# A change to a kernel

A Trainium2 kernel in raw Bass. Each change is traced through the code before it is run; then its result is given, and at the end why.

## The inputs

From the reference program:

~~~python
D_MODEL = 1024
BATCH = 1
SEQ = 512
DEPTH = 1
CHUNK = 64
HEAD_DIM = 64
SWA_Q_HEADS = 8
SWA_KV_HEADS = 2
SWA_WINDOW = 128
WINDOW_CHUNKS = SWA_WINDOW // CHUNK
SWA_BLOCK = 128
FOX_HEADS = 4
SB_HEADS = 4
ATTN_BLOCK = 128
MIX_HEADS = SWA_Q_HEADS + FOX_HEADS + SB_HEADS
MIX_WIDTH = MIX_HEADS * HEAD_DIM
A_Q = SWA_Q_HEADS * HEAD_DIM
A_KV = SWA_KV_HEADS * HEAD_DIM
B_W = FOX_HEADS * HEAD_DIM
C_W = SB_HEADS * HEAD_DIM
IN_SPLITS = (A_Q, A_KV, A_KV, B_W, B_W, B_W, FOX_HEADS, C_W, C_W, C_W)
IN_WIDTH = A_Q + 2 * A_KV + 3 * B_W + FOX_HEADS + 3 * C_W
N_EXPERTS = 32
TOP_K = 4
D_EXPERT = D_MODEL
SWIGLU_LIMIT = 7.0
SWIGLU_ALPHA = 1.702
EXPERT_BLOCK = 256
EPS = 1e-5
kernel_name = "hybrid_chunk_causal_swa_fox_stickbreak_moe"
_drawn_inputs = setup_inputs
def setup_inputs(seed: int = 0) -> dict:
    key = jax.random.key(seed)
    ks = jax.random.split(key, 20)
    nrm = lambda k, shape, s: jax.random.normal(k, shape, jnp.float32) * s
    d = D_MODEL
    return {
        "x": nrm(ks[0], (BATCH, SEQ, d), 1.0),
        "c": nrm(ks[1], (BATCH, d), 1.0),
        "norm1_gain": 1.0 + nrm(ks[2], (DEPTH, d), 0.05),
        "norm2_gain": 1.0 + nrm(ks[3], (DEPTH, d), 0.05),
        "ada_w": nrm(ks[4], (DEPTH, d, 6 * d), 0.5 * d ** -0.5),
        "ada_b": nrm(ks[5], (DEPTH, 6 * d), 0.02),
        "w_in": nrm(ks[6], (DEPTH, d, IN_WIDTH), d ** -0.5),
        "attn_sinks": nrm(ks[7], (DEPTH, SWA_Q_HEADS), 1.0),
        "forget_bias": 1.0 + nrm(ks[8], (DEPTH, FOX_HEADS), 0.5),
        "mix_out_gain": 1.0 + nrm(ks[9], (DEPTH, MIX_WIDTH), 0.05),
        "w_out": nrm(ks[10], (DEPTH, MIX_WIDTH, d), MIX_WIDTH ** -0.5),
        "router_w": nrm(ks[11], (DEPTH, d, N_EXPERTS), d ** -0.5),
        "router_b": nrm(ks[12], (DEPTH, N_EXPERTS), 0.01),
        "expert_w_gate_up": nrm(ks[13], (DEPTH, N_EXPERTS, d, 2 * D_EXPERT), d ** -0.5),
        "expert_b_gate_up": nrm(ks[14], (DEPTH, N_EXPERTS, 2 * D_EXPERT), 0.02),
        "expert_w_down": nrm(ks[15], (DEPTH, N_EXPERTS, D_EXPERT, d), D_EXPERT ** -0.5),
        "expert_b_down": nrm(ks[16], (DEPTH, N_EXPERTS, d), 0.02),
        "final_gain": 1.0 + nrm(ks[17], (d,), 0.05),
    }
def setup_inputs(seed=0):
    import zlib
    import numpy as np
    out = dict(_drawn_inputs(seed))
    spreads = {}
    factors = {'attn_sinks': 64.0,
     'mix_out_gain': 2.738,
     'router_b': 12.698,
     'expert_b_gate_up': 8.0,
     'expert_b_down': 21.518}
    for name, (base, spread) in spreads.items():
        noise = np.random.default_rng([zlib.crc32(name.encode()), seed]).standard_normal(out[name].shape)
        drawn = base * np.exp(spread * noise) if base else spread * noise
        out[name] = __import__('jax').numpy.asarray(drawn.astype(out[name].dtype))
    for name, factor in factors.items():
        out[name] = (out[name] * factor).astype(out[name].dtype)
    return out
~~~

## The kernel

This version passes the check below. Parts that the changes do not touch are left out, as marked.

~~~python
from contextlib import ExitStack
import concourse.bass as bass
from concourse import mybir
F32 = mybir.dt.float32
F32R = mybir.dt.float32r
I32 = mybir.dt.int32
U32 = mybir.dt.uint32
ALU = mybir.AluOpType
ACT = mybir.ActivationFunctionType
AX = mybir.AxisListType
P = 128
SEQ, D = 512, 1024
NT, NK = SEQ // P, D // P
HD = 64
CW = 512
SWA_Q, SWA_KV, FOX, SB = 8, 2, 4, 4
HEADS = SWA_Q + FOX + SB
NE, TOPK = 32, 4
MAX_PASSES = NE + (SEQ * TOPK - NE) // P
NP_TAB = MAX_PASSES + 1
AB = 3
LIMIT, ALPHA, EPS = 7.0, 1.702, 1e-5
NEG = -1e30
QSCALE = HD ** -0.5
SLOTS = 6
KQ = 2
SPLITS = 8
GU_CHUNKS, DN_CHUNKS = 2 * D // CW, D // CW
CHUNKS = GU_CHUNKS + DN_CHUNKS
UPC = NK // KQ
UNITS = CHUNKS * UPC
POOL_Q = 1
USEMS = 8
UTURNS = UNITS // USEMS
LEAD = 2
C_QA, C_KA, C_VA = 0, 512, 640
C_QF, C_KF, C_VF, C_FL = 768, 1024, 1280, 1536
C_QS, C_KS, C_VS = 1540, 1796, 2052
KB = 1024
def build_program(nc, x, c, norm1_gain, norm2_gain, ada_w, ada_b, w_in, attn_sinks, forget_bias,
                  mix_out_gain, w_out, router_w, router_b, w_gu, b_gu, w_dn, b_dn, final_gain, out):
    ctx = ExitStack()
    with ctx:
        base = (nc.sbuf_base + 31) // 32 * 32
        def at(name, shape, dt, offset):
            return nc.alloc_sbuf_tensor_at(name, shape, dt, offset=base + offset)
        ring = at("ring", [P, SLOTS, NK, CW], F32, 0)
        cursor = [96 * KB]
        def small(name, shape, dt):
            size = 4
            for s in shape[1:]:
                size *= s
            t = at(name, shape, dt, cursor[0])
            cursor[0] += (size + 31) // 32 * 32
            return t
        ident = small("ident", [P, P], F32)
        ones = small("ones", [P, P], F32)
        tok_id = small("tok_id", [P, NT], F32)
        slot_iota = small("slot_iota", [P, P], F32)
        expert_of_row = small("expert_of_row", [P, P], F32)
        dest = small("dest", [P, NT, NE], F32)
# ... lines 62 to 64 left out
        iota_e = small("iota_e", [P, NE], F32)
        ybase = small("ybase", [P, NP_TAB], F32)
        ybase_i = small("ybase_i", [P, NP_TAB], I32)
        passes_i = small("passes_i", [P, 1], I32)
        my_slot = small("my_slot", [P, NT, TOPK], F32)
        my_slot_i = small("my_slot_i", [P, NT, TOPK], I32)
        gate = small("gate", [P, NT, TOPK], F32)
# ... lines 72 to 76 left out
        R1, R2, R3, R4 = R0 + 16 * KB, R0 + 32 * KB, R0 + 48 * KB, R0 + 86 * KB
        x_in = at("x_in", [P, NT, D], F32, R0)
        o = at("o", [P, NT, D], F32, R0)
        h2_row = at("h2_row", [P, NT, D], F32, R0)
# ... lines 81 to 87 left out
        h2T = at("h2T", [P, NK, SEQ], F32, R2)
# ... lines 89 to 99 left out
        resid = at("resid", [P, NT, D], F32, R3 + 16 * KB)
# ... lines 101 to 130 left out
        rw = at("rw", [P, NK, NE], F32, R3 + 32 * KB)
# ... lines 132 to 137 left out
        mask = at("mask", [P, NT, NE], F32, R3 + 36 * KB + 128)
        gates_e = at("gates_e", [P, NT, NE], F32, R3 + 36 * KB + 640)
        gsum = at("gsum", [P, NT, 2], F32, R3 + 37 * KB + 128)
        rest = R4
        hot_w = at("hot_w", [P, NT, TOPK, NE], F32, rest)
        count = at("count", [P, NE], F32, rest + 2 * KB)
        nblk = at("nblk", [P, 2, NE], F32, rest + 2 * KB + 128)
# ... lines 145 to 147 left out
        from_pass = at("from_pass", [P, NE], F32, rest + 2 * KB + 768)
        pcmp = at("pcmp", [P, NP_TAB, NE], F32, rest + 3 * KB + 256)
        gT = at("gT", [NE, NT, P], F32, rest + 9 * KB + 256)
        bdn = at("bdn", [NE, D], F32, rest + 12 * KB)
        mixt = at("mixt", [P, CW], F32, rest + 16 * KB)
        m = [R0]
        def moe(name, shape, dt):
            size = 4
            for s in shape[1:]:
                size *= s
            t = at(name, shape, dt, m[0])
            m[0] += size
            return t
        w_hi = moe("w_hi", [P, SPLITS, KQ, CW], F32R)
        w_lo = moe("w_lo", [P, SPLITS, KQ, CW], F32R)
        xT_hi = moe("xT_hi", [P, NK, P], F32R)
        xT_lo = moe("xT_lo", [P, NK, P], F32R)
        aT_hi = moe("aT_hi", [P, NK, P], F32R)
        aT_lo = moe("aT_lo", [P, NK, P], F32R)
        bgu = at("bgu", [P, CW], F32, m[0])
        glu = moe("glu", [P, 2, CW // 2], F32)
        lin = moe("lin", [P, 2, CW // 2], F32)
        sig = moe("sig", [P, 2, CW // 2], F32)
        prod = moe("prod", [P, 2, CW // 2], F32)
        act_out = moe("act_out", [P, 2, CW // 2], F32)
        y_row = moe("y_row", [P, D], F32)
        x_rows = moe("x_rows", [P, D], F32)
        bgu_hi = moe("bgu_hi", [P, CW], F32R)
        bgu_lo = moe("bgu_lo", [P, CW], F32R)
        pick = moe("pick", [P, NT, P], F32)
        ids = moe("ids", [P, 8], I32)
        warm = moe("warm", [P, 8], F32)
        pass_slots = moe("pass_slots", [P, P], F32)
        pick_e = moe("pick_e", [P, P], F32R)
        assert base + m[0] <= nc.sbuf_usable_end, (base + m[0], nc.sbuf_usable_end)
# ... lines 183 to 188 left out
        bank = [ctx.enter_context(nc.psum_tensor(f"bank{i}", [P, 512], F32)) for i in range(8)]
        y_dram = nc.dram_tensor("y_slots", [SEQ * TOPK + P, D], F32, kind="Internal").ap()
        h2_dram = nc.dram_tensor("h2_rows", [SEQ, D], F32, kind="Internal").ap()
        res_dram = nc.dram_tensor("residual", [NT, P, D], F32, kind="Internal").ap()
        mod_dram = nc.dram_tensor("mod_row_dram", [1, 4 * D], F32, kind="Internal").ap()
        def sem(name):
            return ctx.enter_context(nc.semaphore(name))
        ring_loaded = [sem(f"ring_loaded{i}") for i in range(SLOTS)]
        (consts, c_in, x_got, gain_got, mod1_bias, small_got, late_got, x_again, bdn_got, bgu_got) = (sem(n) for n in (
            "consts", "c_in", "x_got", "gain_got", "mod1_bias", "small_got", "late_got", "x_again", "bdn_got", "bgu_got"))
        dve_chain, act_chain = sem("dve_chain"), sem("act_chain")
# ... lines 200 to 211 left out
        hss_ready, hstd_ready, o_norm, ot_done, ot_read = (sem(n) for n in ("hss_ready", "hstd_ready", "o_norm", "ot_done", "ot_read"))
        mix_done, mix_read, x2_ready = sem("mix_done"), sem("mix_read"), sem("x2_ready")
        h2_ready, h2t_done, h2t_read, h2_stored = (sem(n) for n in ("h2_ready", "h2t_done", "h2t_read", "h2_stored"))
        router_done, gate_z, gate_e, gates_ready, mask_ready, rank_done, tables_ready = (sem(n) for n in (
            "router_done", "gate_z", "gate_e", "gates_ready", "mask_ready", "rank_done", "tables_ready"))
        gt_done, gt_read, gb_done, gb_read, resid_ready, res_stored, bgu_ready = (sem(n) for n in (
            "gt_done", "gt_read", "gb_done", "gb_read", "resid_ready", "res_stored", "bgu_ready"))
        split_hi = [sem(f"split_hi{i}") for i in range(USEMS)]
        split_lo = [sem(f"split_lo{i}") for i in range(USEMS)]
        unit_used = [sem(f"unit_used{i}") for i in range(USEMS)]
        pick_step, pick_ready, pick_e_ready = sem("pick_step"), sem("pick_ready"), sem("pick_e_ready")
        ids_done, ids_ready, x_rows_got, xt_done, xt_hi_ready, xt_lo_ready = (sem(n) for n in (
            "ids_done", "ids_ready", "x_rows_got", "xt_done", "xt_hi_ready", "xt_lo_ready"))
# ... lines 225 to 242 left out
        PROJ = [(0, "T", t * P, qaT[:, t, :], QSCALE) for t in range(4)]
# ... lines 244 to 259 left out
        def ada_chunk(i):
            return [(0, CW, ada_v[:, :, i * CW:(i + 1) * CW])]
        STREAM = [(ada_chunk(i), ada_done, i + 1) for i in range(4)]
# ... lines 263 to 286 left out
        def slot_of(ch):
            return (G0 + ch) % SLOTS
        ADA_STEPS = [(m, k) for m in range(len(ada2_chunk)) for k in range(NK)]
        PER_JOB = -(-len(ADA_STEPS) // (len(PROJ) - 1))
        def ada_chunks_over(j):
            return min((j + 1) * PER_JOB, len(ADA_STEPS)) // NK
        load0 = [loads[slot_of(ch)] + 1 for ch in range(CHUNKS)]
        def expert_chunk(e, ch):
            src, n = (w_gu, ch) if ch < GU_CHUNKS else (w_dn, ch - GU_CHUNKS)
            return src[0, bass.ds(e, 1)].rearrange("a (k p) n -> p (a k) n", p=P)[:, :, n * CW:(n + 1) * CW]
        ATT = [("swa", ch, 0) for ch in range(SEQ // HD)]
# ... lines 298 to 301 left out
        NU = len(ATT)
        N_CONST = 19
        def turns(eng, p):
            return [eng.snap(p * UTURNS + (i + 1)) for i in range(UTURNS + 1)]
# ... lines 306 to 337 left out
        def _(pool):
# ... lines 339 to 369 left out
                   allow_small_or_imprecise_dtypes=True).then_inc(consts, 1)
            g.iota(iota_p[:], [[1, NP_TAB]], base=0, channel_multiplier=0,
                   allow_small_or_imprecise_dtypes=True).then_inc(consts, 1)
            pool.wait_ge(tables_ready, 1)
            n_passes = pool.value_load(passes_i[0:1, 0:1], min_val=NE, max_val=MAX_PASSES)
            def fetch_tokens():
                g.indirect_dma_start(
                    out=x_rows[:], out_offset=None, in_=h2_dram, in_offset=bass.IndirectOffsetOnAxis(ap=ids[:, 0:1], axis=0),
                    bounds_check=SEQ - 1, oob_is_err=True).then_inc(x_rows_got, 16)
            def split_low(j):
                ch, q = divmod(j, UPC)
                g.tensor_tensor(w_lo[:, j % SPLITS], ring[:, slot_of(ch), KQ * q:KQ * q + KQ, :],
                                w_hi[:, j % SPLITS].bitcast(F32), ALU.subtract).then_inc(split_lo[j % USEMS], 1)
            pool.wait_ge(h2_stored, 16 * NT)
            pool.wait_ge(ids_ready, 1)
            fetch_tokens()
            for ch in range(LEAD):
                pool.wait_ge(split_hi[ch * UPC + POOL_Q], 1)
                split_low(ch * UPC + POOL_Q)
            with pool.Fori(0, n_passes) as p:
                p1, p2 = pool.snap(p + 1), pool.snap(p + 2)
                nth = [pool.snap(p * GU_CHUNKS + (ch + 1)) for ch in range(GU_CHUNKS)]
                turn = turns(pool, p)
# ... lines 393 to 417 left out
        def _(sc):
            a = nc.scalar
            chain = [0]
            def link(ins):
                chain[0] += 1
                ins.then_inc(act_chain, 1)
                sc.wait_ge(act_chain, chain[0])
# ... lines 425 to 461 left out
            def transposed(u):
                kind, n, _ = ATT[u]
                rows = HD if (kind, n) == ("swa", 0) else P
                cols = SEQ if kind == "swa" else (n + 1) * P
                sc.wait_ge(pt_done, u + 1)
                if u >= AB:
                    sc.wait_ge(pv_done, u - AB + 1)
                a.copy(probT[0:rows, u % AB, 0:cols], bank[3 + u % 2][0:rows, 0:cols]).then_inc(pt_read, 1)
            def outputs(u):
                kind, n, h = ATT[u]
                if kind == "swa" and n % 2 == 1:
                    sc.wait_ge(pv_done, u + 1)
                    a.copy(o[:, n // 2, 0:512], bank[5 + (n // 2) % 2][:]).then_inc(o_read_a, 1)
                if kind == "sb" and h == SB - 1:
                    sc.wait_ge(pv_done, u + 1)
                    a.copy(o[:, n, 768:1024], bank[7 - n % 2][:, 0:256]).then_inc(o_read_a, 1)
# ... lines 478 to 512 left out
            sc.dma_start(head_gain[:], mix_out_gain.rearrange("a (k p) -> p (a k)", p=P), allow_slow_non_contiguous=True).then_inc(late_got, 16)
            sc.dma_start(gain2[:], norm2_gain.broadcast_to([P, D])).then_inc(late_got, 16)
            sc.dma_start(resid[:], xv).then_inc(x_again, 16)
            sc.wait_ge(hss_ready, NT)
            a.activation(hss[:], hss[:], ACT.Sqrt).then_inc(hstd_ready, 1)
            def h2_out(n):
                sc.wait_ge(h2_ready, n + 1)
                sc.dma_start(h2_dram[n * P:(n + 1) * P, :], h2_row[:, n]).then_inc(h2_stored, 16)
                for half in range(2):
                    sc.wait_ge(h2t_done, 2 * n + half + 1)
                    a.copy(h2T[:, 4 * half:4 * half + 4, n * P:(n + 1) * P],
                           bank[4 + 2 * (n % 2) + half][:].rearrange("p (k t) -> p k t", k=4)).then_inc(h2t_read, 1)
# ... lines 525 to 531 left out
                if n >= 1:
                    h2_out(n - 1)
            h2_out(NT - 1)
            sc.dma_start(bdn[:], b_dn[0]).then_inc(bdn_got, 16)
            sc.wait_ge(gate_z, 1)
            a.activation(gate[:], gate[:], ACT.Exp).then_inc(gate_e, 1)
            sc.wait_ge(resid_ready, 2 * NT)
            sc.dma_start(res_dram.rearrange("n p d -> p n d"), resid[:]).then_inc(res_stored, 16)
            sc.wait_ge(h2_stored, 16 * NT)
            sc.wait_ge(res_stored, 16)
            for n in range(4):
                sc.dma_start(bgu[32 * n:32 * n + 32, :], b_gu[0, :, n * CW:(n + 1) * CW]).then_inc(bgu_got, 16)
            def split_high(j):
                ch, q = divmod(j, UPC)
                a.copy(w_hi[:, j % SPLITS], ring[:, slot_of(ch), KQ * q:KQ * q + KQ, :]).then_inc(split_hi[j % USEMS], 1)
            def tokens_high(value):
                sc.wait_ge(xt_done, value)
                a.copy(xT_hi[:, 0:4], bank[6][:].rearrange("p (k t) -> p k t", k=4))
                a.copy(xT_hi[:, 4:8], bank[7][:].rearrange("p (k t) -> p k t", k=4)).then_inc(xt_hi_ready, 1)
            def act_high(ch, p1, p2):
                sc.wait_ge(at_done[ch], p2 if ch >= 2 else p1)
                half = bank[4 + ch % 2][:, 0:256].rearrange("p (k t) -> p k t", k=2)
                a.copy(aT_hi[:, 2 * ch:2 * ch + 2], half).then_inc(at_hi_ready[ch], 1)
            n_passes = sc.value_load(passes_i[0:1, 0:1], min_val=NE, max_val=MAX_PASSES)
            sc.sem_inc(y_stored, 16)
            for hf in range(DN_CHUNKS):
                sc.sem_inc(y_ready[hf], 1)
            for j in range(LEAD * UPC):
                if j % UPC == 0:
                    sc.wait_ge(ring_loaded[slot_of(j // UPC)], 16 * load0[j // UPC])
                split_high(j)
            a.activation(warm[:], ident[:, 0:8], ACT.Sigmoid)
            tokens_high(1)
            with sc.Fori(0, n_passes) as p:
                p1, p2 = sc.snap(p + 1), sc.snap(p + 2)
                nth = [sc.snap(p * GU_CHUNKS + (ch + 1)) for ch in range(GU_CHUNKS)]
                turn = turns(sc, p)
# ... lines 569 to 618 left out
        def _(ve):
            v = nc.vector
            chain = [0]
            def link(ins):
                chain[0] += 1
                ins.then_inc(dve_chain, 1)
                ve.wait_ge(dve_chain, chain[0])
            def wide(ap, n, m):
                return ap.unsqueeze(2).broadcast_to([P, n, m])
# ... lines 628 to 671 left out
            def ada_row(m):
                ve.wait_ge(sum_done, m + 1)
                ve.wait_ge(bias_got[m % 2], 16 * (m // 2 + 1))
                v.tensor_tensor(mod_row[:, m % 2], bank[2 + m % 2][0:1, :], mod_row[:, m % 2], ALU.add).then_inc(row_ready, 1)
# ... lines 676 to 707 left out
            def swa_normalize(u):
                n, b = ATT[u][1], u % AB
                first = HD if n == 0 else 0
                ve.wait_ge(exp_ready, 5 * (u + 1))
                link(v.tensor_tensor(lrow[:, n, :], lrow[:, n, :], sinkd[:, n, :], ALU.add))
                link(v.reciprocal(lrow[:, n, :], lrow[:, n, :]))
                if u >= AB:
                    ve.wait_ge(pt_done, u - AB + 1)
                v.tensor_tensor(prob[:, b].rearrange("p (t j) -> p t j", t=4)[:, :, first:],
                                soft[:, b].rearrange("p (t j) -> p t j", t=4)[:, :, first:],
                                wide(lrow[:, n, :], 4, P - first), ALU.mult).then_inc(swa_ready, 1)
            def fox_outputs(u):
                kind, n, h = ATT[u]
                if kind == "fox" and h == FOX - 1:
                    ve.wait_ge(pv_done, u + 1)
                    link(v.reciprocal(lfox[:, n, :], lfox[:, n, :]))
                    v.tensor_tensor(o[:, n, 512:768].rearrange("p (h d) -> p h d", h=FOX),
                                    bank[7 - n % 2][:, 0:256].rearrange("p (h d) -> p h d", h=FOX),
                                    wide(lfox[:, n, :], FOX, HD), ALU.mult).then_inc(o_read_v, 1)
# ... lines 727 to 798 left out
                link(v.reciprocal(rstd[:, n:n + 1], rstd[:, n:n + 1]))
                link(v.scalar_tensor_tensor(h2_row[:, n], resid[:, n], rstd[:, n:n + 1], scale2, ALU.mult, ALU.mult))
                v.tensor_tensor(h2_row[:, n], h2_row[:, n], shift2, ALU.add).then_inc(h2_ready, 1)
            ve.wait_ge(router_done, 1)
            link(v.tensor_tensor(logit[:], bank[0][:, 0:NT * NE].rearrange("p (n e) -> p n e", n=NT),
                                 rb[:].unsqueeze(1).broadcast_to([P, NT, NE]), ALU.add))
            for n in range(NT):
# ... lines 806 to 830 left out
                                 bank[1][:, 0:NT * NE].rearrange("p (n e) -> p n e", n=NT), ALU.add))
            link(v.scalar_tensor_tensor(dest[:], dest[:], 1.0, mask[:], ALU.add, ALU.mult))
            link(v.tensor_scalar(dest[:], dest[:], -1.0, None, ALU.add))
            for n in range(NT):
                link(v.tensor_tensor(hot_w[:, n], hot[:, n], dest[:, n, :].unsqueeze(1).broadcast_to([P, TOPK, NE]), ALU.mult))
            link(v.tensor_reduce(my_slot[:], hot_w[:], AX.X, ALU.add))
            link(v.tensor_copy(my_slot_i[:], my_slot[:]))
            link(v.tensor_tensor(pcmp[:], pend[:].unsqueeze(1).broadcast_to([P, NP_TAB, NE]), wide(iota_p[:], NP_TAB, NE), ALU.is_le))
            link(v.tensor_reduce(etab[:], pcmp[:], AX.X, ALU.add))
            link(v.tensor_scalar(etab[:], etab[:], float(NE - 1), None, ALU.min))
# ... lines 841 to 845 left out
            link(v.scalar_tensor_tensor(ybase[:], iota_p[:], float(P), ybase[:], ALU.mult, ALU.add))
            link(v.tensor_copy(ybase_i[:], ybase[:]))
            v.tensor_copy(passes_i[:], pend[:, NE - 1:NE]).then_inc(tables_ready, 1)
            ve.wait_ge(gt_done, 1)
            v.tensor_copy(gT[:].rearrange("e n t -> e (n t)"), bank[3][0:NE, :]).then_inc(gt_read, 1)
            for n in range(NT):
                for half in range(2):
                    i = 2 * n + half
                    cs = slice(half * CW, (half + 1) * CW)
                    ve.wait_ge(gb_done, i + 1)
                    if i >= 1:
                        ve.wait_ge(resid_ready, i)
                    v.tensor_tensor(mixt[:], bank[4 + i % 4][:], gate2[:, cs], ALU.mult).then_inc(gb_read, 1)
                    ve.wait_ge(gb_read, i + 1)
                    v.tensor_tensor(resid[:, n, cs], resid[:, n, cs], mixt[:], ALU.add).then_inc(resid_ready, 1)
            def split_low(j):
                ch, q = divmod(j, UPC)
                v.tensor_tensor(w_lo[:, j % SPLITS], ring[:, slot_of(ch), KQ * q:KQ * q + KQ, :],
                                w_hi[:, j % SPLITS].bitcast(F32), ALU.subtract).then_inc(split_lo[j % USEMS], 1)
            def make_pick(dest_col):
                v.tensor_tensor(pick[:], pass_slots[:].unsqueeze(1).broadcast_to([P, NT, P]),
                                dest_col.broadcast_to([P, NT, P]), ALU.is_equal).then_inc(pick_ready, 1)
            def token_ids(value):
                ve.wait_ge(ids_done, value)
                v.tensor_copy(ids[:, 0:1], bank[7][:, 0:1]).then_inc(ids_ready, 1)
            def tokens_low(value):
                ve.wait_ge(xt_hi_ready, value)
                for half in range(2):
                    low = v.tensor_tensor(xT_lo[:, 4 * half:4 * half + 4], bank[6 + half][:].rearrange("p (k t) -> p k t", k=4),
                                          xT_hi[:, 4 * half:4 * half + 4].bitcast(F32), ALU.subtract)
                low.then_inc(xt_lo_ready, 1)
            def act_low(ch, p1):
                ve.wait_ge(at_hi_ready[ch], p1)
                half = bank[4 + ch % 2][:, 0:256].rearrange("p (k t) -> p k t", k=2)
                v.tensor_tensor(aT_lo[:, 2 * ch:2 * ch + 2], half, aT_hi[:, 2 * ch:2 * ch + 2].bitcast(F32),
                                ALU.subtract).then_inc(at_lo_ready[ch], 1)
# ... lines 882 to 887 left out
                ve.sem_inc(unit_used[i], 1)
            for ch in (2, 3):
                ve.sem_inc(at_lo_ready[ch], 1)
            ve.wait_ge(bgu_got, 64)
            odd = bgu[:].rearrange("p (f two) -> p f two", two=2)[:, :, 1]
            link(v.tensor_scalar(odd, odd, 1.0, None, ALU.add))
            link(v.tensor_copy(bgu_hi[:], bgu[:]))
            v.tensor_tensor(bgu_lo[:], bgu[:], bgu_hi[:].bitcast(F32), ALU.subtract).then_inc(bgu_ready, 1)
            ve.wait_ge(bgu_ready, 1)
            link(v.tensor_copy(pass_slots[:], slot_iota[:]))
            make_pick(dest[:, :, 0:1])
            token_ids(1)
            v.tensor_scalar(pick_e[:], expert_of_row[:], 0.0, None, ALU.is_equal).then_inc(pick_e_ready, 1)
            for j in range(LEAD * UPC):
                if j % UPC != POOL_Q:
                    ve.wait_ge(split_hi[j], 1)
                    split_low(j)
            tokens_low(1)
            with ve.Fori(0, n_passes) as p:
                p1, p2 = ve.snap(p + 1), ve.snap(p + 2)
                turn = turns(ve, p)
# ... lines 909 to 956 left out
        def _(pe):
            t = nc.tensor
            def ada(g, i):
                pe.wait_ge(ring_loaded[g % SLOTS], ring_value[g])
                for k in range(NK):
                    mm = t.matmul(bank[i % 2][:], c_rep[:, k, :], ring[:, g % SLOTS, k, :], start=(k == 0), stop=(k == NK - 1))
                mm.then_inc(ada_done, 1)
# ... lines 964 to 979 left out
            def ada_sum(m):
                pe.wait_ge(acc_ready, m + 1)
                if m >= 2:
                    pe.wait_ge(row_ready, m - 1)
                t.matmul(bank[2 + m % 2][0:1, :], ones[:, 0:1], ada_acc[:, m % 2], start=True, stop=True).then_inc(sum_done, 1)
# ... lines 985 to 1109 left out
                        kk = 4 * half + k
                        mm = t.transpose(bank[4 + 2 * (n % 2) + half][:, k * P:(k + 1) * P], o[:, n, kk * P:(kk + 1) * P], ident[:])
                    mm.then_inc(ot_done, 1)
            for n in range(NT):
                pe.wait_ge(ot_read, 2 * n + 2)
                for half in range(2):
                    g, i = OUT0 + half, 2 * n + half
                    pe.wait_ge(ring_loaded[g % SLOTS], ring_value[g])
# ... lines 1118 to 1120 left out
                        mm = t.matmul(bank[i % 4][:], oT[:, k, n * P:(n + 1) * P], ring[:, g % SLOTS, k, :],
                                      start=(k == 0), stop=(k == NK - 1))
                    mm.then_inc(mix_done, 1)
            pe.wait_ge(ot_read, 2 * NT)
            for n in range(NT):
                pe.wait_ge(h2_ready, n + 1)
                for half in range(2):
                    if n >= 2:
                        pe.wait_ge(h2t_read, 2 * (n - 2) + half + 1)
                    for k in range(4):
                        kk = 4 * half + k
                        mm = t.transpose(bank[4 + 2 * (n % 2) + half][:, k * P:(k + 1) * P], h2_row[:, n, kk * P:(kk + 1) * P], ident[:])
                    mm.then_inc(h2t_done, 1)
            pe.wait_ge(mix_read, 2 * NT)
            pe.wait_ge(h2t_read, 2 * NT)
            for n in range(NT):
                for k in range(NK):
                    mm = t.matmul(bank[0][:, n * NE:(n + 1) * NE], h2T[:, k, n * P:(n + 1) * P], rw[:, k, :],
                                  start=(k == 0), stop=(k == NK - 1))
            mm.then_inc(router_done, 1)
            pe.wait_ge(mask_ready, 1)
            for n in range(NT):
                for j in range(n + 1):
                    t.matmul(bank[1][:, n * NE:(n + 1) * NE], ones[:] if j < n else tri_strict[:], mask[:, j, :],
                             start=(j == 0), stop=(j == n))
            for n in range(NT):
                mm = t.matmul(bank[2][:, 0:NE], ones[:], mask[:, n, :], start=(n == 0), stop=(n == NT - 1))
            mm.then_inc(rank_done, 1)
            pe.wait_ge(gates_ready, 1)
            for n in range(NT):
                mm = t.transpose(bank[3][0:NE, n * P:(n + 1) * P], gates_e[:, n, :], ident[:])
            mm.then_inc(gt_done, 1)
            pe.wait_ge(gt_read, 1)
            pe.wait_ge(bdn_got, 16)
            for n in range(NT):
                for half in range(2):
                    i = 2 * n + half
                    if i >= 4:
                        pe.wait_ge(gb_read, i - 3)
                    t.matmul(bank[4 + i % 4][:], gT[:, n, :], bdn[:, half * CW:(half + 1) * CW], start=True, stop=True).then_inc(gb_done, 1)
            pe.wait_ge(gb_read, 2 * NT)
            def token_numbers():
                for n in range(NT):
                    mm = t.matmul(bank[7][:, 0:1], pick[:, n, :], tok_id[:, n:n + 1], start=(n == 0), stop=(n == NT - 1))
                mm.then_inc(ids_done, 1)
            def transpose_tokens():
                for k in range(NK):
                    mm = t.transpose(bank[6 + k // 4][:, (k % 4) * P:(k % 4 + 1) * P], x_rows[:, k * P:(k + 1) * P], ident[:])
                mm.then_inc(xt_done, 1)
            def unit(dst, hi, lo, j, turn, first):
                pe.wait_ge(split_lo[j % USEMS], turn[j // USEMS])
                ch, q = divmod(j, UPC)
                for kk in range(KQ):
                    k = KQ * q + kk
                    w1, w2 = w_hi[:, j % SPLITS, kk, :], w_lo[:, j % SPLITS, kk, :]
                    t.matmul(dst[:], hi[:, k, :], w1, start=(first and k == 0), stop=False)
                    t.matmul(dst[:], hi[:, k, :], w2, start=False, stop=False)
                    mm = t.matmul(dst[:], lo[:, k, :], w1, start=False, stop=(k == NK - 1))
                mm.then_inc(unit_used[j % USEMS], 1)
            def act_transpose(ch, value):
                pe.wait_ge(act_ready[ch], value)
                pe.wait_ge(at_lo_ready[(ch + 2) % 4], pass_value[0])
                for m in range(2):
                    mm = t.transpose(bank[4 + ch % 2][:, m * P:(m + 1) * P],
                                     act_out[:, ch % 2, m * P:(m + 1) * P], ident[:])
                mm.then_inc(at_done[ch], 1)
            n_passes = pe.value_load(passes_i[0:1, 0:1], min_val=NE, max_val=MAX_PASSES)
            for ch in (2, 3):
                pe.sem_inc(at_done[ch], 1)
            pe.wait_ge(pick_ready, 1)
            token_numbers()
            pe.wait_ge(ids_ready, 1)
            pe.wait_ge(x_rows_got, 16)
            transpose_tokens()
            pe.wait_ge(bgu_ready, 1)
            pass_value = [None]
            with pe.Fori(0, n_passes) as p:
                p1, p2 = pe.snap(p + 1), pe.snap(p + 2)
                turn = turns(pe, p)
# ... lines 1200 to 1203 left out
                for ch in range(GU_CHUNKS):
# ... lines 1205 to 1208 left out
                    t.matmul(dst[:], pick_e[rows, :], bgu_lo[rows, :], start=False, stop=False)
                    for q in range(UPC):
                        unit(dst, xT_hi, xT_lo, ch * UPC + q, turn, False)
                        if ch >= 1 and q == 1:
                            act_transpose(ch - 1, p2 if ch - 1 >= 2 else p1)
                        if ch == 0 and q == 3:
                            pe.wait_ge(pick_ready, p2)
# ... lines 1216 to 1228 left out
_INS = ['x', 'c', 'norm1_gain', 'norm2_gain', 'ada_w', 'ada_b', 'w_in', 'attn_sinks', 'forget_bias', 'mix_out_gain',
        'w_out', 'router_w', 'router_b', 'expert_w_gate_up', 'expert_b_gate_up', 'expert_w_down', 'expert_b_down',
        'final_gain']
def kernel(**inputs):
# ... lines 1233 to 1238 left out
    for name in _INS:
        a = _np.ascontiguousarray(inputs[name])
        arrays[f"in_{name}_dram"] = a
        args.append(nc.dram_tensor(f"in_{name}_dram", a.shape, _mybir.dt.from_np(a.dtype), kind="ExternalInput").ap())
    args.append(nc.dram_tensor("out_0_dram", (1, SEQ, D), _mybir.dt.float32, kind="ExternalOutput").ap())
# ... lines 1244 to 1247 left out
~~~

## The check

Each version is built for the chip and then run in the instruction-level simulator with its race detector on. The run must end, and the outputs must be finite and agree with the reference within bounds. A version can fail by a data race, a semaphore race, a deadlock, NaN or inf, wrong values, a read of memory that it has not written, or a refusal by the build. The simulator fills memory that was never written with NaN and refuses most reads of bytes that still belong to an earlier tile.

## Change 1, to the kernel above

~~~diff
--- before.py
+++ after.py
@@ -65,6 +65,7 @@
         iota_e = small("iota_e", [P, NE], F32)
         ybase = small("ybase", [P, NP_TAB], F32)
         ybase_i = small("ybase_i", [P, NP_TAB], I32)
+        warm = small("warm", [P, 8], F32)
         passes_i = small("passes_i", [P, 1], I32)
         my_slot = small("my_slot", [P, NT, TOPK], F32)
         my_slot_i = small("my_slot_i", [P, NT, TOPK], I32)
@@ -138,7 +139,7 @@
         mask = at("mask", [P, NT, NE], F32, R3 + 36 * KB + 128)
         gates_e = at("gates_e", [P, NT, NE], F32, R3 + 36 * KB + 640)
         gsum = at("gsum", [P, NT, 2], F32, R3 + 37 * KB + 128)
-        rest = R4
+        rest = R2
         hot_w = at("hot_w", [P, NT, TOPK, NE], F32, rest)
         count = at("count", [P, NE], F32, rest + 2 * KB)
         nblk = at("nblk", [P, 2, NE], F32, rest + 2 * KB + 128)
@@ -148,8 +149,9 @@
         from_pass = at("from_pass", [P, NE], F32, rest + 2 * KB + 768)
         pcmp = at("pcmp", [P, NP_TAB, NE], F32, rest + 3 * KB + 256)
         gT = at("gT", [NE, NT, P], F32, rest + 9 * KB + 256)
-        bdn = at("bdn", [NE, D], F32, rest + 12 * KB)
-        mixt = at("mixt", [P, CW], F32, rest + 16 * KB)
+        bdn = at("bdn", [NE, D], F32, R1 + 8 * KB)
+        bgu = at("bgu", [P, CW], F32, R1 + 12 * KB)
+        mixt = at("mixt", [P, CW], F32, R1 + 14 * KB)
         m = [R0]
         def moe(name, shape, dt):
             size = 4
@@ -160,23 +162,22 @@
             return t
         w_hi = moe("w_hi", [P, SPLITS, KQ, CW], F32R)
         w_lo = moe("w_lo", [P, SPLITS, KQ, CW], F32R)
-        xT_hi = moe("xT_hi", [P, NK, P], F32R)
-        xT_lo = moe("xT_lo", [P, NK, P], F32R)
         aT_hi = moe("aT_hi", [P, NK, P], F32R)
         aT_lo = moe("aT_lo", [P, NK, P], F32R)
-        bgu = at("bgu", [P, CW], F32, m[0])
         glu = moe("glu", [P, 2, CW // 2], F32)
         lin = moe("lin", [P, 2, CW // 2], F32)
         sig = moe("sig", [P, 2, CW // 2], F32)
         prod = moe("prod", [P, 2, CW // 2], F32)
         act_out = moe("act_out", [P, 2, CW // 2], F32)
         y_row = moe("y_row", [P, D], F32)
+        assert m[0] == R4, (m[0], R4)
         x_rows = moe("x_rows", [P, D], F32)
+        xT_hi = moe("xT_hi", [P, NK, P], F32R)
+        xT_lo = moe("xT_lo", [P, NK, P], F32R)
         bgu_hi = moe("bgu_hi", [P, CW], F32R)
         bgu_lo = moe("bgu_lo", [P, CW], F32R)
         pick = moe("pick", [P, NT, P], F32)
         ids = moe("ids", [P, 8], I32)
-        warm = moe("warm", [P, 8], F32)
         pass_slots = moe("pass_slots", [P, P], F32)
         pick_e = moe("pick_e", [P, P], F32R)
         assert base + m[0] <= nc.sbuf_usable_end, (base + m[0], nc.sbuf_usable_end)
@@ -214,6 +215,7 @@
         h2_ready, h2t_done, h2t_read, h2_stored = (sem(n) for n in ("h2_ready", "h2t_done", "h2t_read", "h2_stored"))
         router_done, gate_z, gate_e, gates_ready, mask_ready, rank_done, tables_ready = (sem(n) for n in (
             "router_done", "gate_z", "gate_e", "gates_ready", "mask_ready", "rank_done", "tables_ready"))
+        bdn_ready = sem("bdn_ready")
         gt_done, gt_read, gb_done, gb_read, resid_ready, res_stored, bgu_ready = (sem(n) for n in (
             "gt_done", "gt_read", "gb_done", "gb_read", "resid_ready", "res_stored", "bgu_ready"))
         split_hi = [sem(f"split_hi{i}") for i in range(USEMS)]
@@ -370,8 +372,6 @@
                    allow_small_or_imprecise_dtypes=True).then_inc(consts, 1)
             g.iota(iota_p[:], [[1, NP_TAB]], base=0, channel_multiplier=0,
                    allow_small_or_imprecise_dtypes=True).then_inc(consts, 1)
-            pool.wait_ge(tables_ready, 1)
-            n_passes = pool.value_load(passes_i[0:1, 0:1], min_val=NE, max_val=MAX_PASSES)
             def fetch_tokens():
                 g.indirect_dma_start(
                     out=x_rows[:], out_offset=None, in_=h2_dram, in_offset=bass.IndirectOffsetOnAxis(ap=ids[:, 0:1], axis=0),
@@ -383,9 +383,11 @@
             pool.wait_ge(h2_stored, 16 * NT)
             pool.wait_ge(ids_ready, 1)
             fetch_tokens()
+            pool.wait_ge(tables_ready, 1)
             for ch in range(LEAD):
                 pool.wait_ge(split_hi[ch * UPC + POOL_Q], 1)
                 split_low(ch * UPC + POOL_Q)
+            n_passes = pool.value_load(passes_i[0:1, 0:1], min_val=NE, max_val=MAX_PASSES)
             with pool.Fori(0, n_passes) as p:
                 p1, p2 = pool.snap(p + 1), pool.snap(p + 2)
                 nth = [pool.snap(p * GU_CHUNKS + (ch + 1)) for ch in range(GU_CHUNKS)]
@@ -513,6 +515,9 @@
             sc.dma_start(head_gain[:], mix_out_gain.rearrange("a (k p) -> p (a k)", p=P), allow_slow_non_contiguous=True).then_inc(late_got, 16)
             sc.dma_start(gain2[:], norm2_gain.broadcast_to([P, D])).then_inc(late_got, 16)
             sc.dma_start(resid[:], xv).then_inc(x_again, 16)
+            sc.dma_start(bdn[:], b_dn[0]).then_inc(bdn_got, 16)
+            for n in range(4):
+                sc.dma_start(bgu[32 * n:32 * n + 32, :], b_gu[0, :, n * CW:(n + 1) * CW]).then_inc(bgu_got, 16)
             sc.wait_ge(hss_ready, NT)
             a.activation(hss[:], hss[:], ACT.Sqrt).then_inc(hstd_ready, 1)
             def h2_out(n):
@@ -532,15 +537,9 @@
                 if n >= 1:
                     h2_out(n - 1)
             h2_out(NT - 1)
-            sc.dma_start(bdn[:], b_dn[0]).then_inc(bdn_got, 16)
             sc.wait_ge(gate_z, 1)
             a.activation(gate[:], gate[:], ACT.Exp).then_inc(gate_e, 1)
-            sc.wait_ge(resid_ready, 2 * NT)
-            sc.dma_start(res_dram.rearrange("n p d -> p n d"), resid[:]).then_inc(res_stored, 16)
-            sc.wait_ge(h2_stored, 16 * NT)
-            sc.wait_ge(res_stored, 16)
-            for n in range(4):
-                sc.dma_start(bgu[32 * n:32 * n + 32, :], b_gu[0, :, n * CW:(n + 1) * CW]).then_inc(bgu_got, 16)
+            a.activation(warm[:], ident[:, 0:8], ACT.Sigmoid)
             def split_high(j):
                 ch, q = divmod(j, UPC)
                 a.copy(w_hi[:, j % SPLITS], ring[:, slot_of(ch), KQ * q:KQ * q + KQ, :]).then_inc(split_hi[j % USEMS], 1)
@@ -552,16 +551,22 @@
                 sc.wait_ge(at_done[ch], p2 if ch >= 2 else p1)
                 half = bank[4 + ch % 2][:, 0:256].rearrange("p (k t) -> p k t", k=2)
                 a.copy(aT_hi[:, 2 * ch:2 * ch + 2], half).then_inc(at_hi_ready[ch], 1)
-            n_passes = sc.value_load(passes_i[0:1, 0:1], min_val=NE, max_val=MAX_PASSES)
             sc.sem_inc(y_stored, 16)
             for hf in range(DN_CHUNKS):
                 sc.sem_inc(y_ready[hf], 1)
-            for j in range(LEAD * UPC):
-                if j % UPC == 0:
-                    sc.wait_ge(ring_loaded[slot_of(j // UPC)], 16 * load0[j // UPC])
+            sc.wait_ge(h2_stored, 16 * NT)
+            sc.wait_ge(router_done, 1)
+            sc.wait_ge(ring_loaded[slot_of(0)], 16 * load0[0])
+            for j in range(UPC):
                 split_high(j)
-            a.activation(warm[:], ident[:, 0:8], ACT.Sigmoid)
             tokens_high(1)
+            sc.wait_ge(resid_ready, 2 * NT)
+            sc.wait_ge(bgu_ready, 1)
+            sc.dma_start(res_dram.rearrange("n p d -> p n d"), resid[:]).then_inc(res_stored, 16)
+            sc.wait_ge(ring_loaded[slot_of(1)], 16 * load0[1])
+            for j in range(UPC, LEAD * UPC):
+                split_high(j)
+            n_passes = sc.value_load(passes_i[0:1, 0:1], min_val=NE, max_val=MAX_PASSES)
             with sc.Fori(0, n_passes) as p:
                 p1, p2 = sc.snap(p + 1), sc.snap(p + 2)
                 nth = [sc.snap(p * GU_CHUNKS + (ch + 1)) for ch in range(GU_CHUNKS)]
@@ -799,6 +804,19 @@
                 link(v.reciprocal(rstd[:, n:n + 1], rstd[:, n:n + 1]))
                 link(v.scalar_tensor_tensor(h2_row[:, n], resid[:, n], rstd[:, n:n + 1], scale2, ALU.mult, ALU.mult))
                 v.tensor_tensor(h2_row[:, n], h2_row[:, n], shift2, ALU.add).then_inc(h2_ready, 1)
+            def make_pick(dest_col):
+                v.tensor_tensor(pick[:], pass_slots[:].unsqueeze(1).broadcast_to([P, NT, P]),
+                                dest_col.broadcast_to([P, NT, P]), ALU.is_equal).then_inc(pick_ready, 1)
+            def token_ids(value):
+                ve.wait_ge(ids_done, value)
+                v.tensor_copy(ids[:, 0:1], bank[7][:, 0:1]).then_inc(ids_ready, 1)
+            ve.wait_ge(bgu_got, 64)
+            odd = bgu[:].rearrange("p (f two) -> p f two", two=2)[:, :, 1]
+            link(v.tensor_scalar(odd, odd, 1.0, None, ALU.add))
+            link(v.tensor_copy(bgu_hi[:], bgu[:]))
+            v.tensor_tensor(bgu_lo[:], bgu[:], bgu_hi[:].bitcast(F32), ALU.subtract).then_inc(bgu_ready, 1)
+            ve.wait_ge(bdn_got, 16)
+            v.tensor_tensor(bdn[:], bdn[:], gate2[0:NE, :], ALU.mult).then_inc(bdn_ready, 1)
             ve.wait_ge(router_done, 1)
             link(v.tensor_tensor(logit[:], bank[0][:, 0:NT * NE].rearrange("p (n e) -> p n e", n=NT),
                                  rb[:].unsqueeze(1).broadcast_to([P, NT, NE]), ALU.add))
@@ -831,9 +849,14 @@
                                  bank[1][:, 0:NT * NE].rearrange("p (n e) -> p n e", n=NT), ALU.add))
             link(v.scalar_tensor_tensor(dest[:], dest[:], 1.0, mask[:], ALU.add, ALU.mult))
             link(v.tensor_scalar(dest[:], dest[:], -1.0, None, ALU.add))
+            link(v.tensor_copy(pass_slots[:], slot_iota[:]))
+            make_pick(dest[:, :, 0:1])
+            ve.wait_ge(gt_done, 1)
+            v.tensor_copy(gT[:].rearrange("e n t -> e (n t)"), bank[3][0:NE, :]).then_inc(gt_read, 1)
             for n in range(NT):
                 link(v.tensor_tensor(hot_w[:, n], hot[:, n], dest[:, n, :].unsqueeze(1).broadcast_to([P, TOPK, NE]), ALU.mult))
             link(v.tensor_reduce(my_slot[:], hot_w[:], AX.X, ALU.add))
+            token_ids(1)
             link(v.tensor_copy(my_slot_i[:], my_slot[:]))
             link(v.tensor_tensor(pcmp[:], pend[:].unsqueeze(1).broadcast_to([P, NP_TAB, NE]), wide(iota_p[:], NP_TAB, NE), ALU.is_le))
             link(v.tensor_reduce(etab[:], pcmp[:], AX.X, ALU.add))
@@ -846,28 +869,16 @@
             link(v.scalar_tensor_tensor(ybase[:], iota_p[:], float(P), ybase[:], ALU.mult, ALU.add))
             link(v.tensor_copy(ybase_i[:], ybase[:]))
             v.tensor_copy(passes_i[:], pend[:, NE - 1:NE]).then_inc(tables_ready, 1)
-            ve.wait_ge(gt_done, 1)
-            v.tensor_copy(gT[:].rearrange("e n t -> e (n t)"), bank[3][0:NE, :]).then_inc(gt_read, 1)
             for n in range(NT):
                 for half in range(2):
                     i = 2 * n + half
                     cs = slice(half * CW, (half + 1) * CW)
                     ve.wait_ge(gb_done, i + 1)
-                    if i >= 1:
-                        ve.wait_ge(resid_ready, i)
-                    v.tensor_tensor(mixt[:], bank[4 + i % 4][:], gate2[:, cs], ALU.mult).then_inc(gb_read, 1)
-                    ve.wait_ge(gb_read, i + 1)
-                    v.tensor_tensor(resid[:, n, cs], resid[:, n, cs], mixt[:], ALU.add).then_inc(resid_ready, 1)
+                    v.tensor_tensor(resid[:, n, cs], resid[:, n, cs], bank[i % 6][:], ALU.add).then_inc(resid_ready, 1)
             def split_low(j):
                 ch, q = divmod(j, UPC)
                 v.tensor_tensor(w_lo[:, j % SPLITS], ring[:, slot_of(ch), KQ * q:KQ * q + KQ, :],
                                 w_hi[:, j % SPLITS].bitcast(F32), ALU.subtract).then_inc(split_lo[j % USEMS], 1)
-            def make_pick(dest_col):
-                v.tensor_tensor(pick[:], pass_slots[:].unsqueeze(1).broadcast_to([P, NT, P]),
-                                dest_col.broadcast_to([P, NT, P]), ALU.is_equal).then_inc(pick_ready, 1)
-            def token_ids(value):
-                ve.wait_ge(ids_done, value)
-                v.tensor_copy(ids[:, 0:1], bank[7][:, 0:1]).then_inc(ids_ready, 1)
             def tokens_low(value):
                 ve.wait_ge(xt_hi_ready, value)
                 for half in range(2):
@@ -888,21 +899,13 @@
                 ve.sem_inc(unit_used[i], 1)
             for ch in (2, 3):
                 ve.sem_inc(at_lo_ready[ch], 1)
-            ve.wait_ge(bgu_got, 64)
-            odd = bgu[:].rearrange("p (f two) -> p f two", two=2)[:, :, 1]
-            link(v.tensor_scalar(odd, odd, 1.0, None, ALU.add))
-            link(v.tensor_copy(bgu_hi[:], bgu[:]))
-            v.tensor_tensor(bgu_lo[:], bgu[:], bgu_hi[:].bitcast(F32), ALU.subtract).then_inc(bgu_ready, 1)
-            ve.wait_ge(bgu_ready, 1)
-            link(v.tensor_copy(pass_slots[:], slot_iota[:]))
-            make_pick(dest[:, :, 0:1])
-            token_ids(1)
             v.tensor_scalar(pick_e[:], expert_of_row[:], 0.0, None, ALU.is_equal).then_inc(pick_e_ready, 1)
+            tokens_low(1)
             for j in range(LEAD * UPC):
                 if j % UPC != POOL_Q:
                     ve.wait_ge(split_hi[j], 1)
                     split_low(j)
-            tokens_low(1)
+            ve.wait_ge(res_stored, 16)
             with ve.Fori(0, n_passes) as p:
                 p1, p2 = ve.snap(p + 1), ve.snap(p + 2)
                 turn = turns(ve, p)
@@ -1110,8 +1113,26 @@
                         kk = 4 * half + k
                         mm = t.transpose(bank[4 + 2 * (n % 2) + half][:, k * P:(k + 1) * P], o[:, n, kk * P:(kk + 1) * P], ident[:])
                     mm.then_inc(ot_done, 1)
-            for n in range(NT):
-                pe.wait_ge(ot_read, 2 * n + 2)
+            def h2_transposed(n):
+                pe.wait_ge(h2_ready, n + 1)
+                for half in range(2):
+                    if n >= 2:
+                        pe.wait_ge(h2t_read, 2 * (n - 2) + half + 1)
+                    for k in range(4):
+                        kk = 4 * half + k
+                        mm = t.transpose(bank[4 + 2 * (n % 2) + half][:, k * P:(k + 1) * P], h2_row[:, n, kk * P:(kk + 1) * P], ident[:])
+                    mm.then_inc(h2t_done, 1)
+            def router(n):
+                pe.wait_ge(h2t_read, 2 * n + 2)
+                if n == 0:
+                    pe.wait_ge(mix_read, 2 * NT - 3)
+                for k in range(NK):
+                    mm = t.matmul(bank[0][:, n * NE:(n + 1) * NE], h2T[:, k, n * P:(n + 1) * P], rw[:, k, :],
+                                  start=(k == 0), stop=(k == NK - 1))
+                if n == NT - 1:
+                    mm.then_inc(router_done, 1)
+            for n in range(NT):
+                pe.wait_ge(ot_read, 2 * n + 2 if n < NT - 1 else 2 * NT)
                 for half in range(2):
                     g, i = OUT0 + half, 2 * n + half
                     pe.wait_ge(ring_loaded[g % SLOTS], ring_value[g])
@@ -1121,26 +1142,16 @@
                         mm = t.matmul(bank[i % 4][:], oT[:, k, n * P:(n + 1) * P], ring[:, g % SLOTS, k, :],
                                       start=(k == 0), stop=(k == NK - 1))
                     mm.then_inc(mix_done, 1)
-            pe.wait_ge(ot_read, 2 * NT)
-            for n in range(NT):
-                pe.wait_ge(h2_ready, n + 1)
-                for half in range(2):
-                    if n >= 2:
-                        pe.wait_ge(h2t_read, 2 * (n - 2) + half + 1)
-                    for k in range(4):
-                        kk = 4 * half + k
-                        mm = t.transpose(bank[4 + 2 * (n % 2) + half][:, k * P:(k + 1) * P], h2_row[:, n, kk * P:(kk + 1) * P], ident[:])
-                    mm.then_inc(h2t_done, 1)
-            pe.wait_ge(mix_read, 2 * NT)
-            pe.wait_ge(h2t_read, 2 * NT)
-            for n in range(NT):
-                for k in range(NK):
-                    mm = t.matmul(bank[0][:, n * NE:(n + 1) * NE], h2T[:, k, n * P:(n + 1) * P], rw[:, k, :],
-                                  start=(k == 0), stop=(k == NK - 1))
-            mm.then_inc(router_done, 1)
+            for n in range(NT):
+                h2_transposed(n)
+                if n >= 1:
+                    router(n - 1)
+            router(NT - 1)
             pe.wait_ge(mask_ready, 1)
             for n in range(NT):
                 for j in range(n + 1):
+                    if n == 0:
+                        pe.wait_ge(mix_read, 2 * NT)
                     t.matmul(bank[1][:, n * NE:(n + 1) * NE], ones[:] if j < n else tri_strict[:], mask[:, j, :],
                              start=(j == 0), stop=(j == n))
             for n in range(NT):
@@ -1150,15 +1161,6 @@
             for n in range(NT):
                 mm = t.transpose(bank[3][0:NE, n * P:(n + 1) * P], gates_e[:, n, :], ident[:])
             mm.then_inc(gt_done, 1)
-            pe.wait_ge(gt_read, 1)
-            pe.wait_ge(bdn_got, 16)
-            for n in range(NT):
-                for half in range(2):
-                    i = 2 * n + half
-                    if i >= 4:
-                        pe.wait_ge(gb_read, i - 3)
-                    t.matmul(bank[4 + i % 4][:], gT[:, n, :], bdn[:, half * CW:(half + 1) * CW], start=True, stop=True).then_inc(gb_done, 1)
-            pe.wait_ge(gb_read, 2 * NT)
             def token_numbers():
                 for n in range(NT):
                     mm = t.matmul(bank[7][:, 0:1], pick[:, n, :], tok_id[:, n:n + 1], start=(n == 0), stop=(n == NT - 1))
@@ -1184,15 +1186,27 @@
                     mm = t.transpose(bank[4 + ch % 2][:, m * P:(m + 1) * P],
                                      act_out[:, ch % 2, m * P:(m + 1) * P], ident[:])
                 mm.then_inc(at_done[ch], 1)
-            n_passes = pe.value_load(passes_i[0:1, 0:1], min_val=NE, max_val=MAX_PASSES)
             for ch in (2, 3):
                 pe.sem_inc(at_done[ch], 1)
             pe.wait_ge(pick_ready, 1)
             token_numbers()
+            def gated_bias(i):
+                n, half = divmod(i, 2)
+                if i >= 6:
+                    pe.wait_ge(resid_ready, i - 5)
+                t.matmul(bank[i % 6][:], gT[:, n, :], bdn[:, half * CW:(half + 1) * CW], start=True, stop=True).then_inc(gb_done, 1)
+            pe.wait_ge(gt_read, 1)
+            pe.wait_ge(bdn_ready, 1)
+            for i in range(6):
+                gated_bias(i)
             pe.wait_ge(ids_ready, 1)
             pe.wait_ge(x_rows_got, 16)
             transpose_tokens()
             pe.wait_ge(bgu_ready, 1)
+            for i in range(6, 2 * NT):
+                gated_bias(i)
+            pe.wait_ge(resid_ready, 2 * NT)
+            n_passes = pe.value_load(passes_i[0:1, 0:1], min_val=NE, max_val=MAX_PASSES)
             pass_value = [None]
             with pe.Fori(0, n_passes) as p:
                 p1, p2 = pe.snap(p + 1), pe.snap(p + 2)
@@ -1209,7 +1223,7 @@
                     t.matmul(dst[:], pick_e[rows, :], bgu_lo[rows, :], start=False, stop=False)
                     for q in range(UPC):
                         unit(dst, xT_hi, xT_lo, ch * UPC + q, turn, False)
-                        if ch >= 1 and q == 1:
+                        if ch >= 1 and q == 2:
                             act_transpose(ch - 1, p2 if ch - 1 >= 2 else p1)
                         if ch == 0 and q == 3:
                             pe.wait_ge(pick_ready, p2)
~~~

### Trace

1. Hunks in order.
 - `warm` moves from the `moe` list to the `small` list.
 - `rest` moves from R4 to R2. `bdn`, `bgu`, `mixt` go to R1+8K, R1+12K, R1+14K.
 - `moe` order: `xT_hi`, `xT_lo` now follow `x_rows`. An assert `m[0] == R4` is added.
 - New semaphore `bdn_ready`.
 - Pool: `tables_ready` wait and `value_load` come later.
 - Scalar: `bdn` and `bgu` loads come early. Residual store, splits and `tokens_high` are reordered, and the `res_stored` wait is dropped.
 - Vector: bias split, pick and ids come earlier, `bdn` is multiplied by `gate2`, `mixt` is unused in the residual loop, and a `res_stored` wait is added.
 - Tensor: router is interleaved with transposes, bias matmuls use banks 0 to 5, and `act_transpose` moves from q 1 to q 2.

2. Space. From R0: `w_hi` 0-32K, `w_lo` 32-64K, `aT_hi` 64-68K, `aT_lo` 68-72K, five 2K buffers to 82K, `y_row` to 86K. R4 is R0+86K, so the assert holds. Then `x_rows` 86-90K, `xT_hi` to 94K, `xT_lo` to 98K, `bgu_hi` to 100K, `bgu_lo` to 102K, `pick` to 104K. `warm` takes 32 bytes off this list and adds 32 to `small`.

3. Do the tables at R2 overwrite `h2T` (R2 to R2+16K)? Its readers are the router matmuls, the last of which increments `router_done`. Vector writes tables such as `hot_w`, `pcmp` and `gT` after `ve.wait_ge(router_done, 1)`. With NP_TAB = 48, `pcmp` is 6K, at 3.25K to 9.25K. `gT` then ends at 11.25K. No overlap among the printed ones.

4. Do the first `split_high` calls overwrite live bytes? Each slot is 4K. j = 0..3 cover R0 to R0+16K, which is `h2_row`. Its store is covered by `h2_stored` 64, its transposes by `router_done` 1. j = 4..7 cover R1, with `bdn` and `bgu`. `resid_ready` 8 implies `gb_done` 8, so `bdn` is read. `bgu_ready` 1 covers `bgu`. Closed.

5. Does `split_low` hit the tables? Pool's j = 1 covers R2+4K to R2+8K, inside `pcmp`. Pool waits `tables_ready`, incremented after the linked reads of `pcmp`. j = 2 covers `gT`. Vector runs it after waiting `gb_done` 8. j = 4..7 cover R3 to R3+16K, below `resid` at R3+16K. Pool's j = 5 needs `split_hi[5]`, issued after `resid_ready` 8, by which time `gate2` has had its last read.

6. Residual store against the loop. `resid` spans R0+64K to R0+80K, where `aT_hi`, `aT_lo`, `glu`, `lin`, `sig` and `prod` live. Scalar no longer waits for `res_stored`. Vector does before its loop. Scalar's `act_high` waits `at_done[ch]`, which needs `act_ready[ch]`. The producer of the activations is in left-out loop lines, and a chain of that kind passes through Vector at `glu`. The printed lines show no earlier writer.

7. The R1 targets. `bdn` and `bgu` are now loaded at R1+8K to R1+14K before the h2 stage. What occupied R1 at that time is in left-out lines (buffers 81 to 99). The location of `oT` and of the modulation rows is not printed, so no overlap can be shown. `bgu_hi` and `bgu_lo` lie above R4 and are written by Vector after its last h2 row.

8. PSUM, mixing to router. Mixing uses bank i % 4 for i = 0..7. Bank 0 holds i = 0 and 4, and `mix_read` 2*4-3 = 5 covers i = 4. Bank 1 holds i = 5, and the rank matmuls into it wait `mix_read` 8, as do banks 2 and 3 that follow. Transposes use banks 4 to 7, with `ot_read` 8 waited before the last mixing row and `h2t_read` 2(n-2)+half+1 for reuse. `router(0)` waits `h2t_read` 2, `router(3)` waits 8.

9. PSUM, bias matmuls. i = 0..5 use banks 0..5. Logits were read before `mask_ready`. The ranks in bank 1 are read before the linked `dest` steps that precede `pick_ready`. The counts in bank 2 are read in a left-out line, which `dest` should depend on. Bank 3 is released by `gt_read`, banks 4 and 5 by `h2t_read` 8. i = 6 and 7 reuse banks 0 and 1 after `resid_ready` 1 and 2. Token numbers use bank 7, whose read is closed by `ids_ready` before `transpose_tokens` writes 6 and 7. The loop starts after `resid_ready` 8. No two engines meet in a bank.

10. Can the new order deadlock? Vector at `gt_done` 1 needs Tensor past `gates_ready`, whose increment is in a left-out part, probably before `dest`. Vector at `token_ids(1)` needs `token_numbers`, which needs only `pick_ready`, already given. Tensor then needs `gt_read` and `bdn_ready`, both earlier on Vector. `x_rows_got` needs Pool, which waits only `h2_stored` and `ids_ready`. Vector's i = 6 waits `gb_done` 7, after Tensor's `transpose_tokens`. Scalar waits `resid_ready` 8 after `tokens_high(1)`, and nothing in Vector's residual loop needs Scalar. Vector's j = 4 needs `split_hi[4]`, which Scalar gives freely. No cycle.

11. `passes_i` visibility. Scalar and Tensor load it after `resid_ready` 8, from a later Vector instruction. The Trainium skill's PSUM page describes the Vector queue as strict FIFO. The old self-waits on `gb_read` are gone. Vector's own load could have leaned on them, yet `gb_done` 7 follows Tensor's `resid_ready` 1, which follows the `passes_i` copy. Pool waits `tables_ready` 1. Closed.

12. Values. (g @ b) * gate2 equals g @ (b * gate2), since `gate2` varies by column. `gate2[0:NE, :]` and `bdn` start at partition 0, so both inputs share a quadrant, which the Trainium skill's VectorE page asks for. The residual add reads one PSUM operand and one SBUF operand, which is legal. `gate2` had no printed wait at its old read, so its load wait is earlier in left-out code. If that wait sat between the new and old reads, this would race, but `scale2` and `shift2` are read just before from what looks like the same load.

13. `rw` is read by `router(0)` sooner. Its load wait is left out. The first h2 row already requires Vector's modulation and gain inputs, so an unwaited load is possible but not shown.

14. `act_transpose` at q 2. PE at chunk ch, q 2 needs splits made about two chunks ahead (LEAD 2, 8 slots). If Scalar waits `at_done[ch-1]`, that needs, of the splits, only units of ch already split. `x_rows`, `xT_hi` and `bgu_hi` no longer overlap `rest`, so early writes are safe. One more semaphore is small growth.

15. Weighing. Every printed alias and bank reuse closes. The riskiest new access is the early `bdn`/`bgu` load into R1, whose previous tenant is unseen. The riskiest printed one is `split_high` for j = 4..7 over `bdn` and `bgu`, closed by `sc.wait_ge(resid_ready, 2 * NT)` and `sc.wait_ge(bgu_ready, 1)`. The forecast is a pass, with a data race as the main alternative.

Verdict before the run: it passes the check (chance of passing: 77 in 100).

### Result

The version passed the check.

## Why change 1 passed

A near version failed with a data race:

~~~text
RaceCondition: Single-core race (core 0)
WRITE(w_lo_143) without proper synchronization with prior op WRITE(pcmp_137) which is DVE instruction #432, but this WRITE is only synchronized with DVE instructions through #430.
Prior Instruction I-2084 : DVE TensorTensor wait:S[dve_chain]>=242 out=[dt.float32@pcmp_137_set:[[1536, 128], [1, 1536]]] in=[dt.float32@pend_133_set:[[32, 128], [0, 48], [1, 32]], dt.float32@iota_p_58_set:[[48, 128], [1, 48], [0, 32]]] op=AluOpType.is_le  update:S[dve_chain]++1
[cut]
~~~

From that version to this one (the hunks that bear on the fault; 5 others are left out):

~~~diff
--- before.py
+++ after.py
@@ -384,8 +384,8 @@
             pool.wait_ge(ids_ready, 1)
             fetch_tokens()
+            pool.wait_ge(tables_ready, 1)
             for ch in range(LEAD):
                 pool.wait_ge(split_hi[ch * UPC + POOL_Q], 1)
                 split_low(ch * UPC + POOL_Q)
-            pool.wait_ge(tables_ready, 1)
             n_passes = pool.value_load(passes_i[0:1, 0:1], min_val=NE, max_val=MAX_PASSES)
             with pool.Fori(0, n_passes) as p:
~~~

The place most easily broken is Pool's first `split_low`, j = 1. With `rest = R2`, its 4 KiB of `w_lo` covers R2+4K to R2+8K, inside `pcmp` (48 × 32 × 4 = 6,144 bytes, R2+3.25K to R2+9.25K). `split_hi[1]` does not protect it: Scalar's first four splits wait for `h2_stored`, `router_done` and the ring, none of them after `pcmp`. `ids_ready` comes from `token_ids(1)`, which stands before the `pcmp` write.

`pool.wait_ge(tables_ready, 1)` ahead of the split loop keeps it right. That increment follows the linked uses of `pcmp`, such as `tensor_reduce(etab[:], pcmp[:], ...)`, so its writes and reads are over.

The near version had this wait after the loop. Its message names WRITE(w_lo_143) against WRITE(pcmp_137), DVE instruction #432, with ordering only through #430. #430 is likely the ids copy, since one linked copy stands between it and `pcmp`. The deciding rule, that overlapping writes by two engines need a semaphore path, comes from the message and the Trainium skill's overview. In the starting kernel, `rest = R4` kept `pcmp` off `w_lo`, and Pool waited for `tables_ready` first. The other differing hunks are not explained by this message.

On a chip. No chip run of this version is shown, and a pass in the simulator leaves that open.

The trace in hindsight. Step 5 decided it: "inside `pcmp`. Pool waits `tables_ready`" is the exact pair and the exact line.

Step 10 overstates: "nothing in Vector's residual loop needs Scalar". `gb_done` 7 follows `x_rows_got`, whose fetch waits for `h2_stored` from Scalar's DMAs. Those are issued before Scalar's `resid_ready` wait, so there is still no cycle.

Step 15 ranks `split_high` for j = 4..7 as the riskiest printed access; the near run exposed Pool's j = 1 instead.

Step 14 says that `xT_hi` no longer overlaps `rest`. It never did: in the starting kernel it stood at R0+64K, over `resid`, while `rest` began at R0+86K. Of the three that it names, only `x_rows` and `bgu_hi` overlapped `rest`.

Steps 6, 7, 9, 10, 12, 13 and 14 lean on left-out lines, as does step 5 for where `gate2` lies. The pass settles, for the simulator, the doubts on R1's earlier tenant, the `rw` and `gate2` loads and `res_stored`.

To carry over. When scratch tables are moved under buffers that another engine fills, compute which slice each early write covers and check that its wait is raised after the last access of the table, not by an earlier step such as the ids copy.
